# A change to a kernel

A Trainium2 kernel in Tile. Each change is traced through the code before it is run; then its result is given, and at the end why.

## The inputs

From the reference program:

~~~python
D_MODEL = 1024
BATCH = 1
SEQ = 2048
DEPTH = 1
DEC_BATCH = 1
DEC_SEQ = 64
PAST_LEN = 1024
CHUNK = 64
D_POOL = D_MODEL // 2
N_POOL_GROUPS = 4
POOL_GROUP = D_POOL // N_POOL_GROUPS
POOL_WINDOWS = (2, 4, 8, 16)
POOL_BUF = max(POOL_WINDOWS) - 1
D_LSTM = D_MODEL - D_POOL
N_HEADS = 4
HEAD_DIM = D_LSTM // N_HEADS
D_MIX = D_POOL + D_LSTM
D_IN = D_POOL + 4 * D_LSTM + 2 * N_HEADS
D_FF = 2816
CONV_W = 3
CONV_BUF = CONV_W - 1
EPS = 1e-6
kernel_name = 'hymba_pool_mlstm_convffn_stream'
_drawn_inputs = setup_inputs
def setup_inputs(seed: int = 0) -> dict:
    key = jax.random.key(seed)
    ks = jax.random.split(key, 32)
    f32 = jnp.float32
    nrm = lambda k, s, sc: jax.random.normal(k, s, f32) * sc
    b_i = nrm(ks[0], (DEPTH, N_HEADS), 0.1)
    b_f = jnp.linspace(3.0, 6.0, N_HEADS, dtype=f32)[None, :] + nrm(ks[1], (DEPTH, N_HEADS), 0.1)
    return {
        'x_prompt': nrm(ks[2], (BATCH, SEQ, D_MODEL), 1.0),
        'x_sample': nrm(ks[3], (DEC_BATCH, DEC_SEQ, D_MODEL), 1.0),
        'state_pool': nrm(ks[4], (DEPTH, DEC_BATCH, POOL_BUF, D_POOL), 1.0),
        'state_mlstm_C': nrm(ks[5], (DEPTH, DEC_BATCH, N_HEADS, HEAD_DIM, HEAD_DIM), 0.1),
        'state_mlstm_n': nrm(ks[6], (DEPTH, DEC_BATCH, N_HEADS, HEAD_DIM), 0.1),
        'state_mlstm_m': jax.random.uniform(ks[7], (DEPTH, DEC_BATCH, N_HEADS), f32, 0.0, 1.0),
        'state_conv': nrm(ks[8], (DEPTH, DEC_BATCH, CONV_BUF, 2 * D_FF), 1.0),
        'c_prompt': nrm(ks[9], (BATCH, D_MODEL), 1.0),
        'c_sample': nrm(ks[10], (DEC_BATCH, D_MODEL), 1.0),
        'w_ada': nrm(ks[11], (DEPTH, D_MODEL, 6 * D_MODEL), 0.5 * D_MODEL ** -0.5),
        'b_ada': nrm(ks[12], (DEPTH, 6 * D_MODEL), 0.01),
        'g_norm1': 1.0 + nrm(ks[13], (DEPTH, D_MODEL), 0.05),
        'w_in': nrm(ks[14], (DEPTH, D_MODEL, D_IN), D_MODEL ** -0.5),
        'b_gate': jnp.concatenate([b_i, b_f], -1),
        'w_pool': nrm(ks[15], (DEPTH, N_POOL_GROUPS, POOL_GROUP, POOL_GROUP), POOL_GROUP ** -0.5),
        's_pool': 1.0 + nrm(ks[16], (DEPTH, D_POOL), 0.05),
        'g_head': 1.0 + nrm(ks[17], (DEPTH, D_LSTM), 0.05),
        'w_out': nrm(ks[18], (DEPTH, D_MIX, D_MODEL), D_MIX ** -0.5),
        'g_norm2': 1.0 + nrm(ks[19], (DEPTH, D_MODEL), 0.05),
        'w_up': nrm(ks[20], (DEPTH, D_MODEL, 2 * D_FF), D_MODEL ** -0.5),
        'w_conv': nrm(ks[21], (DEPTH, CONV_W, 2 * D_FF), CONV_W ** -0.5),
        'b_conv': nrm(ks[22], (DEPTH, 2 * D_FF), 0.01),
        'w_down': nrm(ks[23], (DEPTH, D_FF, D_MODEL), D_FF ** -0.5),
        'g_final': 1.0 + nrm(ks[24], (D_MODEL,), 0.05),
    }
def setup_inputs(seed=0):
    import zlib
    import numpy as np
    out = dict(_drawn_inputs(seed))
    spreads = {}
    factors = {'state_pool': 3.271,
     'state_mlstm_m': 7.52,
     's_pool': 5.561,
     'g_head': 8.0,
     'b_conv': 34.177,
     'state_conv': 4.354}
    for name, (base, spread) in spreads.items():
        noise = np.random.default_rng([zlib.crc32(name.encode()), seed]).standard_normal(out[name].shape)
        drawn = base * np.exp(spread * noise) if base else spread * noise
        out[name] = __import__('jax').numpy.asarray(drawn.astype(out[name].dtype))
    for name, factor in factors.items():
        out[name] = (out[name] * factor).astype(out[name].dtype)
    return out
~~~

## The kernel

This version passes the check below. Parts that the changes do not touch are left out, as marked.

~~~python
from contextlib import ExitStack
import numpy as np
import concourse.bass as bass
import concourse.tile as tile
from concourse import mybir
from concourse._compat import with_exitstack
F32 = mybir.dt.float32
F32R = mybir.dt.float32r
AF = mybir.ActivationFunctionType
ALU = mybir.AluOpType
PSUM = bass.MemoryType.PSUM
DRAM = bass.MemoryType.DRAM
P = 128
D = 1024
KD = D // P
TP, TS = 2048, 64
NTOK = TP + TS
GT = 512
NG = TP // GT
TMAX = GT + TS
NF = 22
PARTS = ((0, 8), (8, 16), (16, 22))
EPS = 1e-6
HD = 128
NH = 4
VC = (256, 264)
WN = 4 * 264
NEG = -1.0e30
# ... lines 29 to 49 stand in the diff
    def m2_ps():
# ... lines 51 to 60 stand in the diff
    ones = cp.tile([P, P], F32, tag="ones", name="ones")
    pool.memset(ones, 1.0)
    half = cp.tile([P, 8], F32, tag="half", name="half")
    pool.memset(half, -0.5)
    ones_r = cp.tile([P, P], F32R, tag="ones_r", name="ones_r")
# ... lines 66 to 123 stand in the diff
    for g in range(NG):
        o = Grp()
        o.g, o.t0 = g, g * GT
        o.last = g == NG - 1
        o.T = TMAX if o.last else GT
        o.blks = [(0, 288), (288, 576)] if o.last else [(0, GT)]
        o.segs = [(0, GT, 0)] + ([(GT, TMAX, 1)] if o.last else [])
        o.chunks = [(c * P, P, 0) for c in range(4)] + ([(GT, TS, 1)] if o.last else [])
        o.tsegs = [(0, 4, P, 0)] + ([(4, 5, TS, 1)] if o.last else [])
        o.pieces = []
        for bi, (lo, hi) in enumerate(o.blks):
            for (a, b, s) in o.segs:
                l, h = max(lo, a), min(hi, b)
# ... lines 137 to 160 stand in the diff
        act.activation(dst[:, 0, :w], src, AF.Copy)
        dve.tensor_tensor(out=dst[:, 1, :w], in0=src, in1=dst[:, 0, :w].bitcast(F32), op=ALU.subtract)
    def sq_acc(ssum, src, T, first):
        if first:
            act.activation(ssum[:, :T], src, AF.Square)
        else:
# ... lines 167 to 172 stand in the diff
            pe.matmul(ps[:n, ti:ti + 1], ssum[:, lo:lo + n], ones[:, 0:1], start=True, stop=True)
        for (a, b, n, s) in o.tsegs:
# ... lines 175 to 182 stand in the diff
        for (a, b, n, s) in o.tsegs:
            lo = a * P
            w = (b - a) * n
            v = dg[:n, lo:lo + w].rearrange("p (t c) -> p t c", c=n)
            dve.tensor_tensor(out=v, in0=ident[:n, :n].unsqueeze(1).broadcast_to([n, b - a, n]),
                              in1=rs[:n, a:b].unsqueeze(2).broadcast_to([n, b - a, n]), op=ALU.mult)
# ... lines 189 to 199 stand in the diff
            dve.scalar_tensor_tensor(out=t[:, a:b], in0=x[:, a:b], scalar=G[:, k, s:s + 1], in1=rb[:, a:b],
                                     op0=ALU.mult, op1=ALU.mult)
            act.activation(dst[:, 0, a:b], t[:, a:b], AF.Identity, bias=sh(k, s))
            dve.scalar_tensor_tensor(out=dst[:, 1, a:b], in0=t[:, a:b], scalar=sh(k, s),
                                     in1=dst[:, 0, a:b].bitcast(F32), op0=ALU.add, op1=ALU.subtract)
    x2d = dr.tile([KD, P, NTOK], F32, tag="x2d", name="x2d")
    RS2 = cp.tile([P, NG, 5], F32, tag="RS2", name="RS2")
# ... lines 207 to 212 stand in the diff
        pool.memset(RHL.bitcast(F32), 0.0)
        M = a1.tile([4, TMAX + 2], F32, tag="M", name="M")
        pool.memset(M[:, 0:1], 0.0)
        dve.tensor_copy(M[:, GT + 1:GT + 2], RV[:, 2:3])
        CS = a1.tile([P, 2, NH, 129], F32, tag="CS", name="CS")
        pool.memset(CS[:, 0], 0.0)
        nc.sync.dma_start(out=CS[:, 1], in_=st_C)
        UH = a1.tile([P, 2, 4, 16], F32, tag="UH", name="UH")
# ... lines 221 to 246 stand in the diff
            pool.memset(va[:, :, :, 128:129], 1.0)
            gt = sm.tile([P, 5, 8], F32, tag="gt", name="gt")
            for hv in range(2):
# ... lines 250 to 256 stand in the diff
                                pe.matmul(ps[ti][:n, :cols], h[4 * kh + k4][:, b, lo:lo + n],
# ... lines 258 to 270 stand in the diff
                pi_, pf_ = m2_ps(), m2_ps()
                for ti in range(a, b):
                    c0 = (ti - a) * n
                    pe.transpose(pi_[:4, c0:c0 + n], gt[:n, ti, 0:4], ident[:n, :n])
# ... lines 275 to 280 left out
            dve.scalar_tensor_tensor(out=e[:4, :T], in0=z[:4, :T], scalar=-1.0, in1=z[:4, :T],
                                     op0=ALU.mult, op1=ALU.max)
            act.activation(e[:4, :T], e[:4, :T], AF.Exp, scale=-1.0)
            act.activation(e[:4, :T], e[:4, :T], AF.Ln, bias=1.0)
            lf = z
# ... lines 286 to 292 stand in the diff
                w = b - a
                m0 = mo[s]
                if s == 0 and o.g > 0:
# ... lines 296 to 305 stand in the diff
                act.activation(R4[64:68, lo:lo + w], M[:, m0:m0 + w], AF.Copy, scale=-1.0)
                def v3(ap):
                    return ap.rearrange("p (t c) -> p t c", c=n)
                mp = v3(M[:, m0 - 1:m0 - 1 + w])[:, :, 0:1].broadcast_to([4, b - a, n])
                dve.tensor_tensor(out=v3(R4[32:36, lo:lo + w]), in0=v3(r[:4, lo:lo + w]), in1=mp, op=ALU.add)
                rl = v3(r[:4, lo:lo + w])[:, :, n - 1:n].broadcast_to([4, b - a, n])
# ... lines 312 to 320 stand in the diff
                    pe.transpose(pt[:n, (ti - a) * P:(ti - a + 1) * P], R4[:, ti * P:ti * P + n], ident)
                for qn in range(4):
                    src = pt[:n, :(b - a) * P].rearrange("p (t c) -> p t c", c=P)[:, :, 32 * qn:32 * qn + 4]
                    if qn == 0:
# ... lines 325 to 352 stand in the diff
            for (a, b, n, s) in o.tsegs:
                lo, w = a * P, (b - a) * n
                pr = m2_ps()
                pe.matmul(pr[:n, :w], E_r[:, hd, :n], RHL[:, lo:lo + w], start=True, stop=False)
                pe.matmul(pr[:n, :w], ident_r[:n, :n], mask_r[:n, :w], start=False, stop=True)
# ... lines 358 to 394 stand in the diff
                dve.reciprocal(out=rc[:n, a:b], in_=dd[:n, a:b])
                dve.tensor_tensor(out=sf[:n, a:b], in0=rc[:n, a:b], in1=rc[:n, a:b], op=ALU.mult)
                dve.scalar_tensor_tensor(out=sf[:n, a:b], in0=sq[:n, a:b], scalar=1.0 / HD, in1=sf[:n, a:b],
                                         op0=ALU.mult, op1=ALU.mult)
                dve.tensor_scalar(out=sf[:n, a:b], in0=sf[:n, a:b], scalar1=EPS, scalar2=None, op0=ALU.add)
                pool.tensor_tensor(out=sf[:n, a:b], in0=sf[:n, a:b], in1=half[:n, :b - a], op=ALU.pow)
                dve.tensor_tensor(out=sf[:n, a:b], in0=sf[:n, a:b], in1=rc[:n, a:b], op=ALU.mult)
# ... lines 402 to 407 stand in the diff
                    pe.transpose(ph[:, c0:c0 + n], nd[:n, ti, 0:128], ident[:n, :n])
                act.activation(hp[:, lo:lo + w], ph[:, :w], AF.Copy, scale=GH[:, hd:hd + 1])
# ... lines 410 to 424 stand in the diff
                act.activation(u[:, d0:d0 + b - a], ps[bi][:, pa:pb], AF.Copy)
            if o.last:
                pool.tensor_copy(u[:, 16 + GT:32 + GT], UH[:, 1, gi, :])
                pool.tensor_copy(PO[:, 0, gi, :], u[:, GT + 1:GT + 16])
                pool.tensor_copy(PO[:, 1, gi, :], u[:, UE - 15:UE])
            else:
                pool.tensor_copy(UH[:, 0, gi, :], u[:, GT:GT + 16])
            cur, sh, st = u, 1, 1
            bufs = [s1, s2]
            for i in range(gi + 1):
                nx = bufs[i % 2]
                pool.tensor_tensor(out=nx[:, st:E], in0=cur[:, st:E], in1=cur[:, st - sh:E - sh], op=ALU.add)
                cur = nx
                sh *= 2
                st += sh
            df = scr()
            for (a, b, s) in o.segs:
                d0 = uo[s]
                n = b - a
                if o.g == 0:
                    dve.tensor_tensor(out=df[:, 0:16], in0=cur[:, 16:32],
                                      in1=C[:, C_CNT + 16 * gi:C_CNT + 16 * gi + 16], op=ALU.mult)
                    dve.tensor_tensor(out=df[:, 0:16], in0=df[:, 0:16], in1=u[:, 16:32], op=ALU.subtract)
# ... lines 448 to 453 stand in the diff
                pe.matmul(pp[:, :hi - lo], WPO[:, gi, :], df[:, lo:hi], start=True, stop=True)
# ... lines 455 to 493 stand in the diff
        nc.sync.dma_start(out=o_m[1], in_=M[:, TMAX + 1:TMAX + 2])
    with ExitStack() as fctx:
        f1 = fctx.enter_context(tc.tile_pool(name="f1", bufs=1))
        f2 = fctx.enter_context(tc.tile_pool(name="f2", bufs=2))
# ... lines 498 to 501 left out
        def conv(o, f, ps, tag):
# ... lines 503 to 517 left out
                return V[:, V_WC + 44 * j + f:V_WC + 44 * j + f + 1]
            act.activation(t[:, :E], ext[:, 2:2 + E], AF.Identity, scale=wc(2), bias=V[:, V_BC + f:V_BC + f + 1])
            for j in (1, 0):
                dve.scalar_tensor_tensor(out=t[:, :E], in0=ext[:, j:j + E], scalar=wc(j), in1=t[:, :E],
# ... lines 522 to 546 stand in the diff
                    E = EX - 2 if o.last else GT
                    act.activation(tg[:, :E], tg[:, :E], AF.Silu)
                    pr = scr()
                    pool.tensor_tensor(out=pr[:, :GT], in0=ta[:, :GT], in1=tg[:, :GT], op=ALU.mult)
                    if o.last:
                        pool.tensor_tensor(out=pr[:, GT:T], in0=ta[:, GT + 2:E], in1=tg[:, GT + 2:E], op=ALU.mult)
# ... lines 553 to 592 stand in the diff
    import concourse.tile as _tile
    from concourse.bass_utils import run_bass_kernel_spmd as _run
    i = {k: np.asarray(v) for k, v in inputs.items()}
    def col(a):
# ... lines 597 to 603 left out
    arrays = {
        "xT": np.concatenate([i["x_prompt"][0], i["x_sample"][0]], 0).T.reshape(KD, P, NTOK),
        "vecs": np.concatenate([
            col(i["g_norm1"][0]), col(i["g_norm2"][0]), col(i["g_final"]), col(i["s_pool"][0]), col(i["g_head"][0]),
# ... lines 608 to 615 stand in the diff
        "w_pool": i["w_pool"][0].transpose(1, 0, 2),
        "w_out": blocks(i["w_out"][0], KD),
        "w_up": blocks(i["w_up"][0], KD),
        "w_down": blocks(i["w_down"][0], NF),
# ... lines 620 to 628 left out
    w_v = (a.pop("w_v0"), a.pop("w_v1"))
    b = {k: nc.dram_tensor(k, s, F32, kind="ExternalOutput").ap() for k, s in outs.items()}
    with _tile.TileContext(nc) as tc:
        tile_layer(tc, w_v=w_v, **a, **b)
# ... lines 633 to 645 left out
~~~

## The check

Each version is built for the chip and then run in the instruction-level simulator with its race detector on. The run must end, and the outputs must be finite and agree with the reference within bounds. A version can fail by a data race, a semaphore race, a deadlock, NaN or inf, wrong values, a read of memory that it has not written, or a refusal by the build. The simulator fills memory that was never written with NaN and refuses most reads of bytes that still belong to an earlier tile. Tile gives a tile its slot at its first write; tiles of one tag take their slots in the order in which the code first writes them, while other ready work may be reordered; a deadlock over slots is found when the kernel is built.

## Change 1, to the kernel above

~~~diff
--- before.py
+++ after.py
@@ -29,21 +29,20 @@
 V_G1, V_G2, V_GF, V_SP, V_GH = 0, 8, 16, 24, 28
 V_BC, V_WC, V_BA, V_CP, V_SC = 32, 76, 208, 256, 272
 NV = 360
-C_ID, C_MASK, C_E, C_L127, C_L63, C_CNT, C_RST = 0, 128, 640, 1152, 1280, 1408, 1472
-NCST = C_RST + TMAX
+C_ID, C_L127, C_L63, C_CNT = 0, 128, 256, 384
+NCST = 448
 @with_exitstack
-def tile_layer(ctx: ExitStack, tc: tile.TileContext, xT, vecs, cst, rowv, w_ada, w_qkou, w_v, w_pool,
+def tile_layer(ctx: ExitStack, tc: tile.TileContext, xT, vecs, cst, rst, rowv, w_ada, w_qkou, w_v, w_pool,
                w_out, w_up, w_down, st_C, st_pool, yT, o_pool, o_C, o_m, o_conv):
     nc = tc.nc
     act, dve, pool, pe = nc.scalar, nc.vector, nc.gpsimd, nc.tensor
     cp = ctx.enter_context(tc.tile_pool(name="cp", bufs=1))
     wp = ctx.enter_context(tc.tile_pool(name="wp", bufs=3))
     hl = ctx.enter_context(tc.tile_pool(name="hl", bufs=2))
-    sp = ctx.enter_context(tc.tile_pool(name="sp", bufs=8))
+    sp = ctx.enter_context(tc.tile_pool(name="sp", bufs=7))
     sm = ctx.enter_context(tc.tile_pool(name="sm", bufs=2))
     pm = ctx.enter_context(tc.tile_pool(name="pm", bufs=4, space=PSUM))
-    p2 = ctx.enter_context(tc.tile_pool(name="p2", bufs=2, space=PSUM))
-    p3 = ctx.enter_context(tc.tile_pool(name="p3", bufs=2, space=PSUM))
+    p2 = ctx.enter_context(tc.tile_pool(name="p2", bufs=4, space=PSUM))
     dr = ctx.enter_context(tc.tile_pool(name="dr", bufs=1, space=DRAM))
     def mm_ps():
         return pm.tile([P, 512], F32, tag="mm", name="mm")
@@ -51,10 +50,25 @@
         return p2.tile([P, 512], F32, tag="m2", name="m2")
     def scr():
         return sp.tile([P, TMAX], F32, tag="scr", name="scr")
+    bg = ([], [])
+    def tick(i=0):
+        q = bg[i]
+        while q:
+            try:
+                next(q[0])
+                return
+            except StopIteration:
+                q.pop(0)
+    def drain(*which):
+        for i in which or (0, 1):
+            while bg[i]:
+                tick(i)
     V = cp.tile([P, NV], F32, tag="V", name="V")
     nc.sync.dma_start(out=V, in_=vecs)
     C = cp.tile([P, NCST], F32, tag="C", name="C")
-    nc.sync.dma_start(out=C, in_=cst)
+    nc.sync.dma_start(out=C, in_=cst[:, :NCST])
+    RST = cp.tile([4, TMAX], F32, tag="RST", name="RST")
+    nc.sync.dma_start(out=RST, in_=rst)
     RV = cp.tile([4, 3], F32, tag="RV", name="RV")
     nc.sync.dma_start(out=RV, in_=rowv)
     ident = C[:, C_ID:C_ID + P]
@@ -66,58 +80,49 @@
     dve.tensor_copy(ones_r, ones)
     ident_r = cp.tile([P, P], F32R, tag="ident_r", name="ident_r")
     dve.tensor_copy(ident_r, ident)
-    mask_r = cp.tile([P, 512], F32R, tag="mask_r", name="mask_r")
-    dve.tensor_copy(mask_r, C[:, C_MASK:C_MASK + 512])
-    E_r = cp.tile([36, NH, P], F32R, tag="E_r", name="E_r")
-    dve.tensor_copy(E_r.rearrange("p h n -> p (h n)"), C[:36, C_E:C_E + 512])
-    WPO = cp.tile([P, 4, P], F32, tag="WPO", name="WPO")
-    nc.sync.dma_start(out=WPO, in_=w_pool)
-    MOD = cp.tile([P, 48, 2], F32, tag="MOD", name="MOD")
+    MOD = cp.tile([P, 6, KD, 2], F32, tag="MOD", name="MOD")
     G1 = cp.tile([P, KD, 2], F32, tag="G1", name="G1")
     G2 = cp.tile([P, KD, 2], F32, tag="G2", name="G2")
     GH = cp.tile([P, NH], F32, tag="GH", name="GH")
-    act.activation(GH, V[:, V_GH:V_GH + NH], AF.Copy, scale=0.5)
+    dve.tensor_scalar(out=GH, in0=V[:, V_GH:V_GH + NH], scalar1=0.5, scalar2=None, op0=ALU.mult)
     CA = cp.tile([P, KD, 2], F32, tag="CA", name="CA")
     act.activation(CA.rearrange("p k s -> p s k"),
                    V[:, V_CP:V_CP + 16].rearrange("p (s k) -> p s k", s=2), AF.Silu)
-    MR = cp.tile([P, 512], F32, tag="MR", name="MR")
+    MR = cp.tile([P, 256], F32, tag="MR", name="MR")
     pool.memset(MR, 0.0)
-    def sh1(k, s):
-        return MOD[:, k, s:s + 1]
-    def gt1(k, s):
-        return MOD[:, 16 + k, s:s + 1]
-    def sh2(k, s):
-        return MOD[:, 24 + k, s:s + 1]
-    def gt2(k, s):
-        return MOD[:, 40 + k, s:s + 1]
-    def ada(r):
+    def modcol(m):
+        return lambda k, s: MOD[:, m, k, s:s + 1]
+    sh1, gt1, sh2, gt2 = modcol(0), modcol(2), modcol(3), modcol(5)
+    def ada(m):
         ps = mm_ps()
         for k in range(KD):
-            for hf in range(2):
-                raw = wp.tile([P, WN], F32, tag="raw", name="raw")
-                nc.sync.dma_start(out=raw[:, :1024], in_=w_ada[r, k, hf])
-                for jj in range(2):
-                    j = 2 * hf + jj
-                    pe.matmul(ps[32 * j:32 * j + 2, :], CA[:, k, :], raw[:, jj * 512:(jj + 1) * 512],
-                              start=(k == 0), stop=(k == KD - 1))
+            raw = wp.tile([P, WN], F32, tag="raw", name="raw")
+            nc.sync.dma_start(out=raw[:, :1024], in_=w_ada[m, k])
+            for j in range(4):
+                pe.matmul(ps[32 * j:32 * j + 2, :256], CA[:, k, :], raw[:, j * 256:(j + 1) * 256],
+                          start=(k == 0), stop=(k == KD - 1))
+            yield
         for j in range(4):
             if j % 2 == 0:
-                act.activation(MR[32 * j:32 * j + 2, :], ps[32 * j:32 * j + 2, :], AF.Copy)
+                act.activation(MR[32 * j:32 * j + 2, :], ps[32 * j:32 * j + 2, :256], AF.Copy)
             else:
-                dve.tensor_copy(MR[32 * j:32 * j + 2, :], ps[32 * j:32 * j + 2, :])
+                dve.tensor_copy(MR[32 * j:32 * j + 2, :], ps[32 * j:32 * j + 2, :256])
+        yield
         pt = m2_ps()
-        for n in range(4):
+        for n in range(2):
             pe.transpose(pt[:, n * P:(n + 1) * P], MR[:, n * P:(n + 1) * P], ident)
-        dst = MOD[:, r * 16:(r + 1) * 16, :].rearrange("p (j n) s -> p j n s", n=4)
-        bia = V[:, V_BA + r * 16:V_BA + (r + 1) * 16].rearrange("p (j n) -> p j n", n=4)
-        for n in range(4):
+        dst = MOD[:, m].rearrange("p (j n) s -> p j n s", n=2)
+        bia = V[:, V_BA + m * 8:V_BA + (m + 1) * 8].rearrange("p (j n) -> p j n", n=2)
+        for n in range(2):
             src = pt[:, n * P:(n + 1) * P].rearrange("p (j t) -> p j t", t=32)
-            for s in range(2):
-                dve.tensor_tensor(out=dst[:, :, n, s], in0=src[:, :, s], in1=bia[:, :, n], op=ALU.add)
-    def gains(Gt, v0, m0):
-        for s in range(2):
-            dve.scalar_tensor_tensor(out=Gt[:, :, s], in0=MOD[:, m0:m0 + 8, s], scalar=1.0,
-                                     in1=V[:, v0:v0 + 8], op0=ALU.add, op1=ALU.mult)
+            dve.tensor_tensor(out=dst[:, :, n, :], in0=src[:, :, 0:2],
+                              in1=bia[:, :, n].unsqueeze(2).broadcast_to([P, 4, 2]), op=ALU.add)
+        if m in (1, 4):
+            Gt, v0 = (G1, V_G1) if m == 1 else (G2, V_G2)
+            dve.scalar_tensor_tensor(out=Gt, in0=MOD[:, m], scalar=1.0,
+                                     in1=V[:, v0:v0 + 8].unsqueeze(2).broadcast_to([P, KD, 2]),
+                                     op0=ALU.add, op1=ALU.mult)
+        yield
     class Grp:
         pass
     groups = []
@@ -137,24 +142,52 @@
                 if l < h:
                     o.pieces.append((bi, l - lo, h - lo, l, h, s))
         groups.append(o)
-    wcount = [0]
-    def load_w(src, n, eng=None):
-        raw = wp.tile([P, WN], F32, tag="raw", name="raw")
-        nc.sync.dma_start(out=raw[:, :n], in_=src)
-        wh = wp.tile([P, WN], F32R, tag="wh", name="wh")
-        act.activation(wh[:, :n], raw[:, :n], AF.Copy)
-        wl = wp.tile([P, WN], F32R, tag="wl", name="wl")
-        wcount[0] += 1
-        (eng or dve).tensor_tensor(out=wl[:, :n], in0=raw[:, :n], in1=wh[:, :n].bitcast(F32), op=ALU.subtract)
-        return wh, wl
+    U_ORDER = (3, 2, 1, 0)
+    stream = []
+    for g in range(NG):
+        stream += [(w_v[hv][kh], 4 * VC[hv]) for hv in range(2) for kh in range(2)]
+        stream += [(w_qkou[b + hd], 1024) for hd in range(NH) for b in (4, 8, 12)]
+        stream += [(w_qkou[gi], 1024) for gi in U_ORDER]
+        stream += [(w_out[n], 1024) for n in range(KD)]
+    for g in range(NG):
+        for (f0, f1_) in PARTS:
+            for f in range(f0, f1_):
+                stream += [(w_up[f], 1024), (w_up[NF + f], 1024)]
+            stream += [(w_down[n, :, f0 * P:f1_ * P], (f1_ - f0) * P) for n in range(KD)]
+    ready = []
+    pos = [0]
+    def fetch():
+        if pos[0] < len(stream):
+            src, n = stream[pos[0]]
+            pos[0] += 1
+            raw = wp.tile([P, WN], F32, tag="raw", name="raw")
+            nc.sync.dma_start(out=raw[:, :n], in_=src)
+            wh = wp.tile([P, WN], F32R, tag="wh", name="wh")
+            act.activation(wh[:, :n], raw[:, :n], AF.Copy)
+            wl = wp.tile([P, WN], F32R, tag="wl", name="wl")
+            dve.tensor_tensor(out=wl[:, :n], in0=raw[:, :n], in1=wh[:, :n].bitcast(F32), op=ALU.subtract)
+            ready.append((wh, wl))
+    def get_w():
+        while len(ready) < 2:
+            n = len(ready)
+            fetch()
+            if len(ready) == n:
+                break
+        return ready.pop(0)
     PASSES = ((0, 0), (0, 1), (1, 0))
-    def gemm(ps, W, mv, o):
-        nk = len(mv)
-        for k in range(nk):
+    def gemm(ps, W, mv, o, ks=None, first=True, last=True, order=None, late=None):
+        order = order or list(range(len(mv)))
+        ks = ks or order
+        for k in ks:
+            if late is not None and k == late:
+                drain(0)
             for pi, (a, b) in enumerate(PASSES):
                 for bi, (lo, hi) in enumerate(o.blks):
                     pe.matmul(ps[bi][:, :hi - lo], W[a][:, k * P:(k + 1) * P], mv[k][:, b, lo:hi],
-                              start=(k == 0 and pi == 0), stop=(k == nk - 1 and pi == 2))
+                              start=(k == order[0] and pi == 0), stop=(k == order[-1] and pi == 2))
+            if order.index(k) % 2 == 1:
+                tick(0)
+        tick(1)
     def hl_tile(k):
         return hl.tile([P, 2, TMAX], F32R, tag=f"hl{k}", name=f"hl{k}")
     def split(dst, src, w):
@@ -167,6 +200,8 @@
             s = scr()
             act.activation(s[:, :T], src, AF.Square)
             pool.tensor_tensor(out=ssum[:, :T], in0=ssum[:, :T], in1=s[:, :T], op=ALU.add)
+    def ssum_tile():
+        return sp.tile([P, TMAX], F32, tag="ssum", name="ssum", bufs=1)
     def rstd_cols(ssum, o, out):
         ps = m2_ps()
         for ti, (lo, n, s) in enumerate(o.chunks):
@@ -175,8 +210,8 @@
             dve.tensor_scalar(out=out[:n, a:b], in0=ps[:n, a:b], scalar1=1.0 / D, scalar2=EPS,
                               op0=ALU.mult, op1=ALU.add)
             pool.tensor_tensor(out=out[:n, a:b], in0=out[:n, a:b], in1=half[:n, :b - a], op=ALU.pow)
-    def bcast(rs, o):
-        rb = scr()
+    def bcast(rs, o, box):
+        rb = sp.tile([P, TMAX], F32, tag="rb", name="rb", bufs=1)
         dg = scr()
         dh = sp.tile([P, TMAX], F32R, tag="scr", name="dh")
         dl = sp.tile([P, TMAX], F32R, tag="scr", name="dl")
@@ -189,11 +224,17 @@
             act.activation(dh[:n, lo:lo + w], dg[:n, lo:lo + w], AF.Copy)
             dve.tensor_tensor(out=dl[:n, lo:lo + w], in0=dg[:n, lo:lo + w], in1=dh[:n, lo:lo + w].bitcast(F32),
                               op=ALU.subtract)
+        yield
+        yield
+        for (a, b, n, s) in o.tsegs:
+            lo = a * P
+            w = (b - a) * n
             ps = m2_ps()
             pe.matmul(ps[:, :w], ones_r[:n, :], dh[:n, lo:lo + w], start=True, stop=False)
             pe.matmul(ps[:, :w], ones_r[:n, :], dl[:n, lo:lo + w], start=False, stop=True)
             act.activation(rb[:, lo:lo + w], ps[:, :w], AF.Copy)
-        return rb
+        box.append(rb)
+        yield
     def modulate(dst, x, k, rb, G, sh, o):
         t = scr()
         for (a, b, s) in o.segs:
@@ -207,6 +248,49 @@
     with ExitStack() as actx:
         a1 = actx.enter_context(tc.tile_pool(name="a1", bufs=1))
         a2 = actx.enter_context(tc.tile_pool(name="a2", bufs=2))
+        def load_x(k, o):
+            x = scr()
+            nc.sync.dma_start(out=x[:, :o.T], in_=xT[k, :, o.t0:o.t0 + o.T])
+            return x
+        def norm1(o, box):
+            ssum = ssum_tile()
+            for k in range(KD):
+                x = load_x(k, o)
+                sq_acc(ssum, x[:, :o.T], o.T, k == 0)
+                if k % 4 == 3:
+                    yield
+            yield
+            rs = sm.tile([P, 5], F32, tag="rs", name="rs")
+            rstd_cols(ssum, o, rs)
+            yield
+            yield
+            yield from bcast(rs, o, box)
+        def norm1_apply(o, box, h):
+            for k in range(KD):
+                x = load_x(k, o)
+                d = hl_tile(k)
+                modulate(d, x, k, box[0], G1, sh1, o)
+                h.append(d)
+                yield
+        box, h = [], []
+        bg[0].append(norm1(groups[0], box))
+        tick(0)
+        tick(0)
+        bg[1].append(ada(1))
+        drain(1)
+        drain(0)
+        bg[1].append(ada(0))
+        drain(1)
+        bg[0].append(norm1_apply(groups[0], box, h))
+        drain(0)
+        WPO = a1.tile([P, 4, P], F32, tag="WPO", name="WPO")
+        nc.sync.dma_start(out=WPO, in_=w_pool)
+        mask_r = a1.tile([P, 512], F32R, tag="mask_r", name="mask_r")
+        E_r = a1.tile([36, NH, P], F32R, tag="E_r", name="E_r")
+        for (dst, c0, np_) in ((mask_r, 0, P), (E_r.rearrange("p h n -> p (h n)"), 512, 36)):
+            t = scr()
+            nc.sync.dma_start(out=t[:np_, :512], in_=cst[:np_, NCST + c0:NCST + c0 + 512])
+            dve.tensor_copy(dst, t[:np_, :512])
         R4 = a1.tile([P, TMAX], F32, tag="R4", name="R4")
         pool.memset(R4, 0.0)
         RHL = a1.tile([36, TMAX], F32R, tag="RHL", name="RHL")
@@ -221,26 +305,6 @@
         pool.memset(UH[:, 0], 0.0)
         nc.sync.dma_start(out=UH[:, 1], in_=st_pool)
         PO = a1.tile([P, 2, 4, 15], F32, tag="PO", name="PO")
-        def load_x(k, o):
-            x = scr()
-            nc.sync.dma_start(out=x[:, :o.T], in_=xT[k, :, o.t0:o.t0 + o.T])
-            return x
-        def norm1(o):
-            ssum = scr()
-            for k in range(KD):
-                x = load_x(k, o)
-                sq_acc(ssum, x[:, :o.T], o.T, k == 0)
-            rs = sm.tile([P, 5], F32, tag="rs", name="rs")
-            rstd_cols(ssum, o, rs)
-            return bcast(rs, o)
-        def norm1_apply(o, rb):
-            h = []
-            for k in range(KD):
-                x = load_x(k, o)
-                d = hl_tile(k)
-                modulate(d, x, k, rb, G1, sh1, o)
-                h.append(d)
-            return h
         def proj_v(o, h):
             nt = len(o.chunks)
             va = a1.tile([P, 5, NH, 129], F32, tag="va", name="va")
@@ -250,7 +314,7 @@
                 cols = VC[hv]
                 ps = [mm_ps() if ti < 4 else m2_ps() for ti in range(nt)]
                 for kh in range(2):
-                    W = load_w(w_v[hv][kh], 4 * cols)
+                    W = get_w()
                     for ti, (lo, n, s) in enumerate(o.chunks):
                         for k4 in range(4):
                             for pi, (a, b) in enumerate(PASSES):
@@ -258,13 +322,15 @@
                                           W[a][:, k4 * cols:(k4 + 1) * cols],
                                           start=(kh == 0 and k4 == 0 and pi == 0),
                                           stop=(kh == 1 and k4 == 3 and pi == 2))
+                        tick(0)
+                    tick(1)
                 for ti, (lo, n, s) in enumerate(o.chunks):
                     if hv == 1:
                         dve.tensor_copy(gt[:n, ti, :], ps[ti][:n, 256:264])
                     act.activation(va[:n, ti, 2 * hv:2 * hv + 2, 0:128],
                                    ps[ti][:n, :256].rearrange("p (h v) -> p h v", v=128), AF.Copy)
             return va, gt
-        def gate_rows(o, gt):
+        def gate_rows(o, gt, cols):
             T = o.T
             ir, z = scr(), scr()
             for (a, b, n, s) in o.tsegs:
@@ -286,7 +352,7 @@
             dve.scalar_tensor_tensor(out=lf[:4, :T], in0=z[:4, :T], scalar=0.0, in1=e[:4, :T],
                                      op0=ALU.min, op1=ALU.subtract)
             b_ = scr()
-            dve.tensor_tensor_scan(out=b_[:4, :T], data0=C[:4, C_RST:C_RST + T], data1=lf[:4, :T], initial=0.0,
+            dve.tensor_tensor_scan(out=b_[:4, :T], data0=RST[:, :T], data1=lf[:4, :T], initial=0.0,
                                    op0=ALU.mult, op1=ALU.add)
             mo = [1, GT + 2]
             for (a, b, s) in o.segs:
@@ -296,10 +362,10 @@
                     dve.tensor_copy(M[:, 0:1], M[:, GT:GT + 1])
                 dve.tensor_tensor_scan(out=M[:, m0:m0 + w], data0=lf[:4, a:b], data1=ir[:4, a:b],
                                        initial=M[:, m0 - 1:m0], op0=ALU.add, op1=ALU.max)
-            r = scr()
             cc = e
             dve.tensor_tensor(out=cc[:4, :T], in0=ir[:4, :T], in1=b_[:4, :T], op=ALU.subtract)
             act.activation(R4[0:4, :T], cc[:4, :T], AF.Copy)
+            r = ir
             for (a, b, n, s) in o.tsegs:
                 lo, w, m0 = a * P, (b - a) * n, mo[s]
                 dve.tensor_tensor(out=r[:4, lo:lo + w], in0=b_[:4, lo:lo + w], in1=M[:, m0:m0 + w], op=ALU.subtract)
@@ -312,9 +378,10 @@
                 dve.tensor_tensor(out=v3(R4[96:100, lo:lo + w]), in0=v3(cc[:4, lo:lo + w]), in1=rl, op=ALU.add)
             act.activation(RHL[0:4, :T], r[:4, :T], AF.Copy)
             dve.tensor_tensor(out=RHL[32:36, :T], in0=r[:4, :T], in1=RHL[0:4, :T].bitcast(F32), op=ALU.subtract)
+            for _ in range(7):
+                yield
             CL = sm.tile([P, 5, 4, 4], F32, tag="CL", name="CL")
             GL = sm.tile([P, 20], F32, tag="GL", name="GL")
-            pb = m2_ps()
             for (a, b, n, s) in o.tsegs:
                 pt = m2_ps()
                 for ti in range(a, b):
@@ -325,28 +392,35 @@
                         dve.tensor_copy(CL[:n, a:b, qn, :], src)
                     else:
                         act.activation(CL[:n, a:b, qn, :], src, AF.Exp)
+            yield
+            yield
+            pb = m2_ps()
             for (a, b, n, s) in o.tsegs:
                 sel = C[:n, (C_L127 if s == 0 else C_L63):][:, :P]
-                for ti in range(a, b):
-                    pe.matmul(pb[:, ti * 4:ti * 4 + 4], sel, CL[:n, ti, 1, :], start=True, stop=True)
+                pe.matmul(pb[:, 4 * a:4 * b], sel, CL[:n, a:b, 1, :], start=True, stop=True)
             dve.tensor_copy(GL[:, :4 * len(o.chunks)], pb[:, :4 * len(o.chunks)])
-            return CL, GL
+            cols += [CL, GL]
+            yield
         def evac(o, ps, dst, fn, **kw):
             for bi, (lo, hi) in enumerate(o.blks):
                 act.activation(dst[:, lo:hi], ps[bi][:, :hi - lo], fn, **kw)
-        def proj(o, h, blk):
-            W = load_w(w_qkou[blk], 1024)
+        def proj(o, h):
+            W = get_w()
             ps = [mm_ps() for _ in o.blks]
             gemm(ps, W, h, o)
             return ps
-        def lstm(o, hd, h, va, CL, GL, mix):
+        def proj_qko(o, h):
+            q = a2.tile([P, TMAX], F32, tag="q", name="q")
+            evac(o, proj(o, h), q, AF.Copy)
+            k = a2.tile([P, TMAX], F32, tag="k", name="k")
+            evac(o, proj(o, h), k, AF.Copy, scale=HD ** -0.5)
+            th = a2.tile([P, TMAX], F32, tag="th", name="th")
+            evac(o, proj(o, h), th, AF.Tanh, scale=0.5)
+            return q, k, th
+        def lstm(o, hd, qko, va, cols, mix):
             T = o.T
-            q = a2.tile([P, TMAX], F32, tag="q", name="q")
-            evac(o, proj(o, h, 4 + hd), q, AF.Copy)
-            k = a2.tile([P, TMAX], F32, tag="k", name="k")
-            evac(o, proj(o, h, 8 + hd), k, AF.Copy, scale=HD ** -0.5)
-            th = a2.tile([P, TMAX], F32, tag="th", name="th")
-            evac(o, proj(o, h, 12 + hd), th, AF.Tanh, scale=0.5)
+            q, k, th = qko
+            CL, GL = cols
             at = a2.tile([P, TMAX], F32, tag="at", name="at")
             kw = a2.tile([P, 5, P], F32, tag="kw", name="kw")
             nd = a2.tile([P, 5, 129], F32, tag="nd", name="nd")
@@ -358,37 +432,44 @@
                 for ti in range(a, b):
                     c0 = (ti - a) * n
                     act.activation(at[:n, ti * P:ti * P + n], pr[:n, c0:c0 + n], AF.Exp, bias=CL[:n, ti, 0, hd:hd + 1])
+            yield
+            for (a, b, n, s) in o.tsegs:
+                lo, w = a * P, (b - a) * n
+                pk = m2_ps()
+                for ti in range(a, b):
+                    pe.transpose(pk[:n, (ti - a) * P:(ti - a + 1) * P], k[:, ti * P:ti * P + n], ident)
+                dve.tensor_tensor(out=kw[:n, a:b, :], in0=pk[:n, :(b - a) * P].rearrange("p (t c) -> p t c", c=P),
+                                  in1=CL[:n, a:b, 3, hd:hd + 1].broadcast_to([n, b - a, P]), op=ALU.mult)
+            yield
+            for (a, b, n, s) in o.tsegs:
+                lo, w = a * P, (b - a) * n
                 pq = m2_ps()
                 for ti in range(a, b):
                     c0 = (ti - a) * n
                     pe.matmul(pq[:n, c0:c0 + n], k[:, ti * P:ti * P + n], q[:, ti * P:ti * P + n],
                               start=True, stop=True)
                 dve.tensor_tensor(out=at[:n, lo:lo + w], in0=at[:n, lo:lo + w], in1=pq[:n, :w], op=ALU.mult)
-                pk = m2_ps()
-                for ti in range(a, b):
-                    pe.transpose(pk[:n, (ti - a) * P:(ti - a + 1) * P], k[:, ti * P:ti * P + n], ident)
-                dve.tensor_tensor(out=kw[:n, a:b, :], in0=pk[:n, :(b - a) * P].rearrange("p (t c) -> p t c", c=P),
-                                  in1=CL[:n, a:b, 3, hd:hd + 1].broadcast_to([n, b - a, P]), op=ALU.mult)
+            yield
+            yield
             sq = sm.tile([P, 5], F32, tag="sq", name="sq")
             for ti, (lo, n, s) in enumerate(o.chunks):
-                pc = p3.tile([P, 3, 129], F32, tag="pc", name="pc")
+                pc = p2.tile([P, 3, 129], F32, tag="m2", name="pc")
+                pe.matmul(pc[:, 2, :], kw[:n, ti, :], va[:n, ti, hd, :], start=True, stop=True)
+                pe.matmul(pc[:n, 1, :], q[:, lo:lo + n], CS[:, s, hd, :], start=True, stop=True)
                 pe.matmul(pc[:n, 0, :], at[:n, lo:lo + n], va[:n, ti, hd, :], start=True, stop=True)
-                pe.matmul(pc[:n, 1, :], q[:, lo:lo + n], CS[:, s, hd, :], start=True, stop=True)
-                pe.matmul(pc[:, 2, :], kw[:n, ti, :], va[:n, ti, hd, :], start=True, stop=True)
-                act.activation(nd[:n, ti, :], pc[:n, 0, :], AF.Copy)
                 dve.scalar_tensor_tensor(out=CS[:, s, hd, :], in0=CS[:, s, hd, :],
                                          scalar=GL[:, ti * 4 + hd:ti * 4 + hd + 1], in1=pc[:, 2, :],
                                          op0=ALU.mult, op1=ALU.add)
+                act.activation(nd[:n, ti, :], pc[:n, 0, :], AF.Copy)
                 dve.scalar_tensor_tensor(out=nd[:n, ti, :], in0=pc[:n, 1, :], scalar=CL[:n, ti, 1, hd:hd + 1],
                                          in1=nd[:n, ti, :], op0=ALU.mult, op1=ALU.add)
                 jk = sm.tile([P, P], F32, tag="jk", name="jk")
                 act.activation(jk[:n, :], nd[:n, ti, 0:128], AF.Square, accum_out=sq[:n, ti:ti + 1])
+                yield
             dd = sm.tile([P, 5], F32, tag="dd", name="dd")
             rc = sm.tile([P, 5], F32, tag="rc", name="rc")
             sf = sm.tile([P, 5], F32, tag="sf", name="sf")
-            hp = scr()
-            for (a, b, n, s) in o.tsegs:
-                lo, w = a * P, (b - a) * n
+            for (a, b, n, s) in o.tsegs:
                 den = nd[:n, a:b, 128]
                 dve.scalar_tensor_tensor(out=dd[:n, a:b], in0=den, scalar=-1.0, in1=den, op0=ALU.mult, op1=ALU.max)
                 dve.tensor_tensor(out=dd[:n, a:b], in0=dd[:n, a:b], in1=CL[:n, a:b, 2, hd], op=ALU.max)
@@ -402,6 +483,12 @@
                 hs = nd[:n, a:b, 0:128]
                 dve.tensor_tensor(out=hs, in0=hs, in1=sf[:n, a:b].unsqueeze(2).broadcast_to([n, b - a, P]),
                                   op=ALU.mult)
+            yield
+            yield
+            yield
+            hp = scr()
+            for (a, b, n, s) in o.tsegs:
+                lo, w = a * P, (b - a) * n
                 ph = m2_ps()
                 for ti in range(a, b):
                     c0 = (ti - a) * n
@@ -410,15 +497,15 @@
             dve.scalar_tensor_tensor(out=hp[:, :T], in0=th[:, :T], scalar=1.0, in1=hp[:, :T],
                                      op0=ALU.add, op1=ALU.mult)
             split(mix, hp[:, :T], T)
-        def poolmix(o, gi, h, mix):
+            yield
+        UE = 16 + GT + 16 + TS
+        def poolmix(o, gi, ps, mix):
             w = 2 << gi
-            UE = 16 + GT + 16 + TS
             u = a1.tile([P, UE], F32, tag="u", name="u")
             s1 = a1.tile([P, UE], F32, tag="s1", name="s1")
             s2 = a1.tile([P, UE], F32, tag="s2", name="s2")
             E = UE if o.last else 16 + GT
             pool.tensor_copy(u[:, 0:16], UH[:, 0, gi, :])
-            ps = proj(o, h, gi)
             uo = (16, GT + 32)
             for (bi, pa, pb, a, b, s) in o.pieces:
                 d0 = uo[s] + a - (GT if s else 0)
@@ -448,6 +535,8 @@
                     a, d0, n = 16, 32, n - 16
                 dve.scalar_tensor_tensor(out=df[:, a:b], in0=cur[:, d0:d0 + n], scalar=1.0 / w, in1=u[:, d0:d0 + n],
                                          op0=ALU.mult, op1=ALU.subtract)
+            for _ in range(1 + gi):
+                yield
             sc = V[:, V_SP + gi:V_SP + gi + 1]
             for (lo, hi) in o.blks:
                 pp = m2_ps()
@@ -455,39 +544,55 @@
                 act.activation(mix[:, 0, lo:hi], pp[:, :hi - lo], AF.Copy, scale=sc)
                 dve.scalar_tensor_tensor(out=mix[:, 1, lo:hi], in0=pp[:, :hi - lo], scalar=sc,
                                          in1=mix[:, 0, lo:hi].bitcast(F32), op0=ALU.mult, op1=ALU.subtract)
+            yield
+        def stat2(o, ssum):
+            yield
+            yield
+            rstd_cols(ssum, o, RS2[:, o.g, :])
+            yield
         def outproj(o, mix):
-            ssum = scr()
+            ssum = ssum_tile()
             for n in range(KD):
-                W = load_w(w_out[n], 1024)
+                x = load_x(n, o)
+                W = get_w()
                 ps = [mm_ps() for _ in o.blks]
-                gemm(ps, W, mix, o)
-                x = load_x(n, o)
+                gemm(ps, W, mix, o, order=[4, 5, 6, 7, 3, 2, 1, 0], late=0 if n == 0 else None)
                 for (bi, pa, pb, a, b, s) in o.pieces:
                     dve.scalar_tensor_tensor(out=x[:, a:b], in0=ps[bi][:, pa:pb], scalar=gt1(n, s), in1=x[:, a:b],
                                              op0=ALU.mult, op1=ALU.add)
                 nc.sync.dma_start(out=x2d[n, :, o.t0:o.t0 + o.T], in_=x[:, :o.T])
                 sq_acc(ssum, x[:, :o.T], o.T, n == 0)
-            rstd_cols(ssum, o, RS2[:, o.g, :])
-        rb = norm1(groups[0])
-        ada(0)
-        gains(G1, V_G1, 8)
-        h = norm1_apply(groups[0], rb)
+            bg[0].append(stat2(o, ssum))
         for o in groups:
+            drain(1)
             va, gt = proj_v(o, h)
-            CL, GL = gate_rows(o, gt)
+            drain(0)
+            if o.g < 3:
+                bg[1].append(ada(2 + o.g))
+            elif o.g == 3:
+                pass
+            cols = []
+            bg[0].append(gate_rows(o, gt, cols))
             mix = [hl_tile(k) for k in range(KD)]
+            box, hn = [], []
             for hd in range(NH):
-                lstm(o, hd, h, va, CL, GL, mix[4 + hd])
-            if o.g == 0:
-                ada(1)
-                ada(2)
-                gains(G2, V_G2, 32)
-            for gi in range(4):
-                poolmix(o, gi, h, mix[gi])
+                qko = proj_qko(o, h)
+                if hd == 0:
+                    drain(0)
+                bg[0].append(lstm(o, hd, qko, va, cols, mix[4 + hd]))
+                if hd == 1 and o.g == 0:
+                    bg[1].append(ada(5))
+                if hd == 2 and not o.last:
+                    bg[1].append(norm1(groups[o.g + 1], box))
+            for gi in U_ORDER:
+                ps = proj(o, h)
+                bg[0].append(poolmix(o, gi, ps, mix[gi]))
+            drain(1)
             if not o.last:
-                rb = norm1(groups[o.g + 1])
-                h = norm1_apply(groups[o.g + 1], rb)
+                bg[1].append(norm1_apply(groups[o.g + 1], box, hn))
             outproj(o, mix)
+            h = hn
+        drain()
         nc.sync.dma_start(out=o_pool, in_=PO)
         nc.sync.dma_start(out=o_C, in_=CS)
         nc.sync.dma_start(out=o_m[0], in_=M[:, GT:GT + 1])
@@ -522,25 +627,56 @@
                                          op0=ALU.mult, op1=ALU.add)
             return t
         def up(o, h, f, tag):
-            W = load_w(w_up[f], 1024)
+            W = get_w()
             ps = [mm_ps() for _ in o.blks]
             gemm(ps, W, h, o)
             return conv(o, f, ps, tag)
+        def load_x2(o):
+            x3 = []
+            for k in range(KD):
+                x = f2.tile([P, TMAX], F32, tag=f"x{k}", name=f"x{k}")
+                nc.sync.dma_start(out=x[:, :o.T], in_=x2d[k, :, o.t0:o.t0 + o.T])
+                x3.append(x)
+            return x3
+        def norm2_apply(o, x3, box, h):
+            for k in range(KD):
+                d = hl_tile(k)
+                modulate(d, x3[k], k, box[0], G2, sh2, o)
+                h.append(d)
+                yield
+        def final(o, x3, ssum):
+            T = o.T
+            yield
+            rs = sm.tile([P, 5], F32, tag="rs", name="rs")
+            rstd_cols(ssum, o, rs)
+            yield
+            yield
+            box = []
+            yield from bcast(rs, o, box)
+            rb = box[0]
+            for k in range(KD):
+                dve.scalar_tensor_tensor(out=x3[k][:, :T], in0=x3[k][:, :T], scalar=V[:, V_GF + k:V_GF + k + 1],
+                                         in1=rb[:, :T], op0=ALU.mult, op1=ALU.mult)
+                nc.sync.dma_start(out=yT[k, :, o.t0:o.t0 + T], in_=x3[k][:, :T])
+                if k % 2:
+                    yield
+        x3 = load_x2(groups[0])
+        box, h = [], []
+        bg[0].append(bcast(RS2[:, 0, :], groups[0], box))
+        drain()
+        bg[0].append(norm2_apply(groups[0], x3, box, h))
+        drain()
         for o in groups:
             T = o.T
-            x3 = []
-            h = []
-            for k in range(KD):
-                x = f2.tile([P, TMAX], F32, tag=f"x{k}", name=f"x{k}")
-                nc.sync.dma_start(out=x[:, :T], in_=x2d[k, :, o.t0:o.t0 + T])
-                x3.append(x)
-            rb = bcast(RS2[:, o.g, :], o)
-            for k in range(KD):
-                d = hl_tile(k)
-                modulate(d, x3[k], k, rb, G2, sh2, o)
-                h.append(d)
-            for (f0, f1_) in PARTS:
+            for pi, (f0, f1_) in enumerate(PARTS):
+                nf = f1_ - f0
+                lastp = pi == len(PARTS) - 1
                 av = []
+                if lastp and not o.last:
+                    drain(0)
+                    x3n = load_x2(groups[o.g + 1])
+                    box, hn = [], []
+                    bg[0].append(bcast(RS2[:, o.g + 1, :], groups[o.g + 1], box))
                 for f in range(f0, f1_):
                     ta = up(o, h, f, "a")
                     tg = up(o, h, NF + f, "g")
@@ -553,40 +689,50 @@
                     d = hl_tile(f - f0)
                     split(d, pr[:, :T], T)
                     av.append(d)
-                for n in range(KD):
-                    nf = f1_ - f0
-                    W = load_w(w_down[n, :, f0 * P:f1_ * P], nf * P)
-                    ps = [m2_ps() for _ in o.blks]
-                    gemm(ps, W, av, o)
+                if lastp and not o.last:
+                    drain(0)
+                    bg[1].append(norm2_apply(groups[o.g + 1], x3n, box, hn))
+                if lastp:
+                    ssum = ssum_tile()
+                def down_evac(n, ps):
                     for (bi, pa, pb, a, b, s) in o.pieces:
                         dve.scalar_tensor_tensor(out=x3[n][:, a:b], in0=ps[bi][:, pa:pb], scalar=gt2(n, s),
                                                  in1=x3[n][:, a:b], op0=ALU.mult, op1=ALU.add)
-            ssum = scr()
-            for k in range(KD):
-                sq_acc(ssum, x3[k][:, :T], T, k == 0)
-            rs = sm.tile([P, 5], F32, tag="rs", name="rs")
-            rstd_cols(ssum, o, rs)
-            rb = bcast(rs, o)
-            for k in range(KD):
-                dve.scalar_tensor_tensor(out=x3[k][:, :T], in0=x3[k][:, :T], scalar=V[:, V_GF + k:V_GF + k + 1],
-                                         in1=rb[:, :T], op0=ALU.mult, op1=ALU.mult)
-                nc.sync.dma_start(out=yT[k, :, o.t0:o.t0 + T], in_=x3[k][:, :T])
+                    if lastp:
+                        sq_acc(ssum, x3[n][:, :T], T, n == 0)
+                order = list(range(nf))
+                Ws = [get_w(), get_w()]
+                pss = [[m2_ps() for _ in o.blks] for _ in Ws]
+                for W, ps in zip(Ws, pss):
+                    gemm(ps, W, av, o, ks=order[:-1], order=order)
+                for n, (W, ps) in enumerate(zip(Ws, pss)):
+                    gemm(ps, W, av, o, ks=order[-1:], order=order)
+                    down_evac(n, ps)
+                for n in range(2, KD):
+                    W = get_w()
+                    ps = [m2_ps() for _ in o.blks]
+                    gemm(ps, W, av, o)
+                    down_evac(n, ps)
+            drain()
+            bg[0].append(final(o, x3, ssum))
+            if not o.last:
+                x3, h = x3n, hn
+        drain()
         nc.sync.dma_start(out=o_conv, in_=OC)
 def _constants():
-    c = np.zeros((P, NCST), np.float32)
+    c = np.zeros((P, NCST + 1024), np.float32)
     c[:, C_ID:C_ID + P] = np.eye(P)
-    s = np.arange(P)
-    m = np.where(s[:, None] > s[None, :], NEG, 0.0)
-    c[:, C_MASK:C_MASK + 512] = np.tile(m, (1, 4))
-    for h in range(NH):
-        c[h, C_E + h * P:C_E + (h + 1) * P] = 1.0
-        c[32 + h, C_E + h * P:C_E + (h + 1) * P] = 1.0
     c[127, C_L127:C_L127 + P] = 1.0
     c[63, C_L63:C_L63 + P] = 1.0
     for g in range(4):
         cnt = np.minimum(2 << g, np.arange(16) + 1).astype(np.float32)
         c[:, C_CNT + 16 * g:C_CNT + 16 * g + 16] = np.float32(1.0) / cnt
-    c[:, C_RST:C_RST + TMAX] = (np.arange(TMAX) % P != 0)
+    s = np.arange(P)
+    m = np.where(s[:, None] > s[None, :], NEG, 0.0)
+    c[:, NCST:NCST + 512] = np.tile(m, (1, 4))
+    for h in range(NH):
+        c[h, NCST + 512 + h * P:NCST + 512 + (h + 1) * P] = 1.0
+        c[32 + h, NCST + 512 + h * P:NCST + 512 + (h + 1) * P] = 1.0
     return c
 def kernel(**inputs):
     import concourse.bacc as _bacc
@@ -608,8 +754,9 @@
             col(i["b_conv"][0]), col(i["w_conv"][0]), col(i["b_ada"][0]), col(i["c_prompt"][0]),
             col(i["c_sample"][0]), sc], 1),
         "cst": _constants(),
+        "rst": np.tile((np.arange(TMAX) % P != 0).astype(np.float32), (4, 1)),
         "rowv": np.stack([i["b_gate"][0, :4], i["b_gate"][0, 4:], i["state_mlstm_m"][0, 0]], 1),
-        "w_ada": i["w_ada"][0].reshape(KD, P, 3, 2, 1024).transpose(2, 0, 3, 1, 4),
+        "w_ada": i["w_ada"][0].reshape(KD, P, 6, 1024).transpose(2, 0, 1, 3),
         "w_qkou": blocks(np.concatenate([w_in[:, :1536], w_in[:, 2048:2560]], 1), KD),
         "w_v0": v_cols[0].reshape(2, 4, P, 256).transpose(0, 2, 1, 3).reshape(2, P, 1024),
         "w_v1": v_cols[1].reshape(2, 4, P, 264).transpose(0, 2, 1, 3).reshape(2, P, 1056),
~~~

### Trace

1. The hunks, in order.
- Constants: the mask and E blocks leave `C`. `RST` becomes its own tile, `sp` goes from 8 to 7 buffers, and `p3` merges into `p2` (4 banks).
- `bg`, `tick` and `drain`: two queues of generators, advanced one step per tick.
- `ada`: six blocks of 1024 columns, with `MOD` shaped `[P, 6, KD, 2]` and `MR` 256 wide.
- `stream`, `fetch`, `get_w`: weights are loaded ahead, tags `raw`, `wh`, `wl`.
- `gemm`: gains `ks`, `order`, `late` and ticks.
- `ssum` and `rb` get tags with one buffer. `bcast`, `norm1`, `norm1_apply`, `gate_rows`, `lstm`, `poolmix` become generators.
- `WPO`, `mask_r`, `E_r` move to `a1`. `outproj` takes the order `[4, 5, 6, 7, 3, 2, 1, 0]`.
- The second phase prefetches `x3`, runs `final` in the background, and splits the first two down projections.
- Host: `rst` is added and `w_ada` reshaped.

2. PSUM: `pm` 4 plus `p2` 4 gives 8 banks, the eight of 2 KiB that the Trainium skill's page on PSUM states. `pc` is 3 × 129 × 4 = 1548 bytes, inside one bank. Its three matmuls each start and stop in their own columns, and none accumulates later, so clearing the bank's bits costs nothing.

3. `ada`: does the column map hold? Column j·256 + n·128 + p of block m lies on row 32j of `MR`, and the transpose puts it at column 32j of piece n. `dst[:, :, n, s]` has k = 2j + n, and the bias column m·8 + 2j + n agrees. `MOD[:, 1]` and `MOD[:, 4]` feed the gains, `modcol(0), modcol(2), modcol(3), modcol(5)` the rest. Blocks 1 and 0 are drained first. Group 0 queues 2 and then 5, both finished by the `drain(1)` before `outproj`. Blocks 3 and 4 follow in groups 1 and 2. All six are written in time.

4. Constants: `cst[:, :NCST]` is 448 wide; the mask is at 448 and E at 960 in both host and kernel. `RST` is `[4, TMAX]` from `rst` of 4 rows. These agree.

5. Weight slots: `get_w` fetches to two ready and pops one, so one in use plus one ready fits three buffers. In the down projection `Ws = [get_w(), get_w()]` holds two and leaves one ready, three in all. The next fetch needs the slot of `Ws[0]`, whose reads are already written by then. The stream order matches: v, then q/k/o blocks `b + hd`, then u in `U_ORDER`, then out. This closes.

6. `gate_rows` writes `cols` only as it runs. Its yields are 7 + 2 + 1 = 10. The three projections of head 0 give 12 ticks, and `drain(0)` follows before `lstm` is queued. So `CL, GL = cols` finds both.

7. The mixer tiles: is every `mix[k]` written before `outproj` reads it? `gemm` ticks queue 0 after positions 1, 3, 5 and 7, so four steps per projection. `tick` uses one `next` per call; an exhausted generator is popped within the same call.
- `lstm` for a group with 4 chunks yields 1 + 1 + 2 + 4 + 3 + 1 = 12 times; `split(mix, ...)` is in step 12.
- Head 1's three projections give 12 ticks and finish `lstm` 0. Head 2 finishes `lstm` 1, and head 3 finishes `lstm` 2. `lstm` 3 is then queued.

8. The pool projections of group 0 follow, in order 3, 2, 1, 0, each appending `poolmix` after its four ticks. `poolmix` has `for _ in range(1 + gi): yield`, then the matmul and the write of `mix`, then a last yield. So gi = 3 writes in step 5, gi = 2 in step 4, gi = 1 in step 3, gi = 0 in step 2.
- The four projections give 16 ticks. `lstm` 3 takes 12, leaving 4, and `poolmix` 3 stands at step 4 of 5.
- `drain(1)` touches only queue 1.

9. `outproj`, n = 0, by position:
- Positions 0 and 1 (k = 4, 5): `mix[4]`, `mix[5]` are written. The tick after position 1 runs step 5 of `poolmix` 3, which writes `mix[3]`.
- Positions 2 and 3 (k = 6, 7): written. The tick runs step 1 of `poolmix` 2.
- Position 4 (k = 3): written just before.
- Position 5 (k = 2): `mix[2]` has had only step 1 of 4. No instruction writing it exists yet.

10. Does `late` close this? The call passes `late=0 if n == 0 else None`, and the test is `if late is not None and k == late: drain(0)`. It fires at k = 0, position 7, the last of the order. Positions 5 and 6 (k = 2, 1) precede it. The matmul with `mv[2][:, b, lo:hi]` is therefore issued before the `act.activation(mix[:, 0, lo:hi], ...)` that fills it; the same holds for `mix[1]`.

11. Could another write fill that tile? `mix = [hl_tile(k) for k in range(KD)]` only names tiles; only `poolmix` writes entries 0 to 3. A tile has its slot at its first write, and here a read comes first. Dependencies follow the order of the code, so the later write cannot order itself before this read. In group 0 the second slot of `hl2` has no earlier tenant either.

12. The last group, with 5 chunks, needs 13 steps per `lstm`. Its 36 + 16 = 52 ticks after head 0 are used up by the four `lstm` runs, so `poolmix` 3 has two steps at position 4 and `mix[3]` is unwritten too. Group 0 fails earlier.

13. The remaining places. `norm1_apply` starts by `tick(1)` after the first `gemm`, so its `hn` tiles come after all of `mix`, and the slots of `h` are free by then. In the down projection two pairs of `m2` fill four banks in the last group, with nothing in queue 0 needing one. Neither adds an earlier failure.

14. The certain fault is the read of `mix[2]` in the first `outproj`, on every schedule, since the step counts are fixed while the code is being laid out. The forecast is a read of a tile never written.

Verdict before the run: it reads memory that it has not written, or goes out of bounds (chance of passing: 4 in 100).

### Result

The version read memory that it had not written, or went out of bounds.

~~~text
RuntimeError: Attempt to read data for sbuf tensor hl2_613 (id: 112) accessed memory that's uninitialized
~~~

## Trying a fix

Step 10 found it: `hl2_613` is `mix[2]`, read at position 5 while `late=0` fires at position 7. The drain must precede position 4, because step 12 leaves `mix[3]` unwritten in the last group. `late=3` covers entries 3, 2, 1 and 0.

~~~diff
--- before.py
+++ after.py
@@ -557,5 +557,5 @@
                 W = get_w()
                 ps = [mm_ps() for _ in o.blks]
-                gemm(ps, W, mix, o, order=[4, 5, 6, 7, 3, 2, 1, 0], late=0 if n == 0 else None)
+                gemm(ps, W, mix, o, order=[4, 5, 6, 7, 3, 2, 1, 0], late=3 if n == 0 else None)
                 for (bi, pa, pb, a, b, s) in o.pieces:
                     dve.scalar_tensor_tensor(out=x[:, a:b], in0=ps[bi][:, pa:pb], scalar=gt1(n, s), in1=x[:, a:b],
~~~

Before k = 3, `drain(0)` lays out every remaining `poolmix` step, so all four entries have writers in every group. The last group's 52 ticks finish four 13-step `lstm` runs, so entries 4 to 7 are written too. The drained steps take `m2`, `scr` and `u` slots, never `mm`, and wait on no open sum. The build already passed with later steps. What remains is a second fault behind the first, likely in the second phase. Chance of passing: 85 in 100.

The patched version passed the check.

The run confirms that with `drain(0)` ahead of k = 3 the first `gemm` of `outproj` reads only written tiles; the patched version was not run on a chip. It does not show the last group's fault by itself. The patch cures the order and gives up the stepping of the remaining pool generators between positions 4 and 7. Fewer yields in `poolmix` before its write might also do. The forecast's slot list leaves out `s1`, `s2` and the `hl` slots of the `mix` tiles.

## Why change 1 failed

The rule comes from the code: a generator's writes exist only once it has been stepped, so every `mix[k]` needs its writing step laid out before the block that reads it. Before the change `poolmix` was a plain function that wrote its entry in full before `outproj` was called, so no read order could overtake it.

A chip would be harmed: the matmul would multiply stale bytes, since the code issues the write after the read (not run).

The trace in hindsight. Steps 9 and 10 decided it: step 9 counts the ticks up to the read, and step 10 places the forced drain in the order. Both hold.

The recounted numbers hold: 10 yields in `gate_rows`, 12 in `lstm` with four chunks, 16 pool ticks, four left over, 52 ticks for 4 × 13 in the last group.

Step 12's case was never reached by the failing run. In the patched version the drain comes before k = 3 there too, while the 52 ticks just finish the four `lstm` runs. The tick counts and the order behind steps 9 and 10 stand in printed lines; the bias column of step 3 also depends on `col`, whose body is left out.

To carry over. When work moves into generators stepped by ticks, count the steps each needs against the ticks before its first consumer, and where the ticks fall short, check that a forced drain comes before that consumer in the actual loop order, not in index order.
